# A change to a kernel

A Trainium2 kernel in raw Bass. Each change is traced through the code before it is run; then its result is given, and at the end why.

## The inputs

From the reference program:

~~~python
D_MODEL = 1024
BATCH = 1
SEQ = 256
DEPTH = 2
CHUNK = 64
D_PLE = 256
N_EVEN = (DEPTH + 1) // 2
N_ODD = DEPTH // 2
D_FF = 2816
A_HEADS = 8
A_KV_HEADS = 2
A_GROUP = A_HEADS // A_KV_HEADS
A_HEAD_DIM = 64
A_WIDTH = A_HEADS * A_HEAD_DIM
A_KV_WIDTH = A_KV_HEADS * A_HEAD_DIM
A_WINDOW = 128
A_PREV_CHUNKS = A_WINDOW // CHUNK
B_WIDTH = 512
B_BLOCKS = 8
B_BLOCK = B_WIDTH // B_BLOCKS
B_CONV = 4
RG_C = 8.0
AB_PROJ = A_WIDTH + 2 * A_KV_WIDTH + 2 * B_WIDTH
C_HEADS = 8
C_HEAD_DIM = 128
C_WIDTH = C_HEADS * C_HEAD_DIM
C_CONV = 4
C_PROJ = 4 * C_WIDTH + 2 * C_HEADS
DN_ALPHA = (2.0 * DEPTH) ** 0.25
DN_BETA = (8.0 * DEPTH) ** -0.25
LN_EPS = 1e-5
NORM_EPS = 1e-6
NEG = -1e30
GRID_W = 64
CTX_LEN = 256
HEAD_DIM = 64
A_GROUP_2 = A_HEADS // A_KV_HEADS
B_HEADS = 8
NA_ROWS = 8
NA_COLS = 16
Q_BLOCK = 128
ROPE_THETA = 10000.0
MLA_HEADS = 16
MLA_Q_LORA = 768
MLA_KV_LORA = 256
MLA_NOPE_DIM = 64
MLA_ROPE_DIM = 32
MLA_V_DIM = 64
CONV_WIDTH = 3
N_MOD = 6
EPS = 1e-6
def setup_inputs(seed=0):
    out = dict(first_inputs(seed))
    for name, value in second_inputs(seed + 1).items():
        if name != "x":
            out[name + "_2"] = value
    return out
def setup_inputs(seed=0):
    import zlib
    import numpy as np
    out = dict(_drawn_inputs(seed))
    spreads = {}
    factors = {'ple_bg': 8.0,
     'a_sinks': 8.0,
     'b_conv_b': 5.25,
     'b_ba': 8.0,
     'b_bx': 8.0,
     'c_norm_g': 8.0,
     'ctx_2': 5.83,
     'l0_q_gain_2': 8.0,
     'l0_k_gain_2': 8.0,
     'l0_rpb_2': 27.446,
     'l0_ln1_b_2': 2.795,
     'l0_conv_b_2': 8.0,
     'l0_ln2_b_2': 2.795,
     'l1_cq_gain_2': 8.0,
     'l1_ckv_gain_2': 8.0,
     'l1_w_uq_2': 5.629,
     'l1_ln1_b_2': 2.929,
     'l1_conv_b_2': 36.611,
     'l1_ln2_b_2': 2.867}
    for name, (base, spread) in spreads.items():
        noise = np.random.default_rng([zlib.crc32(name.encode()), seed]).standard_normal(out[name].shape)
        drawn = base * np.exp(spread * noise) if base else spread * noise
        out[name] = jnp.asarray(drawn.astype(out[name].dtype))
    for name, factor in factors.items():
        out[name] = (out[name] * factor).astype(out[name].dtype)
    return out
~~~

## The kernel

This version passes the check below. Parts that the changes do not touch are left out, as marked.

~~~python
from contextlib import ExitStack
import numpy as np
import concourse.bass as bass
from concourse import mybir
F32 = mybir.dt.float32
F32R = mybir.dt.float32r
ACT = mybir.ActivationFunctionType
ALU = mybir.AluOpType
AX = mybir.AxisListType
P = 128
D = 1024
KC = D // P
# ... lines 13 to 53 left out
CONSTS = [("ident", 128), ("mean", 128), ("ones", 128), ("mean64", 128), ("rot", 128),
# ... lines 55 to 86 left out
def _plan():
    raw = ffn = proj = 0
    for name, count in SECTIONS:
# ... lines 90 to 139 left out
        j0 = sum(1 for section, _ in AT if section == name)
# ... lines 141 to 153 left out
                FREED.append(("scored", 2 * (j + 1) if name == "alibi" else 12 + 4 * (j + 1)))
            else:
                raw += RAW[name][j]
                FREED.append(("raw", raw))
    first, last, both = TILE0["c_k"], TILE0["c_out"] + 8, TILE0["l0"]
    turn = {"ffn1_1": 0, "ffn2_1": 4, "l1": 0}
    gate = TILE0["ple_g_1"]
    for i in range(len(TILES)):
        name = max((k for k in reversed(TILE0) if TILE0[k] <= i), key=TILE0.get)
        if name == "ple_g_1":
            BUF.append((4, 5, 2, 3, 4, 5, 0, 1)[i - gate])
        elif first <= i < last:
            BUF.append((i - first) % 4)
        elif both <= i < both + 7 * NPAIR:
            BUF.append((i - both) % 4)
        else:
            BUF.append((i - TILE0[name] + turn[name]) % NB if name in turn else i % NB)
        PREV.append(max((j for j in range(i) if BUF[j] == BUF[i]), default=None))
NB = 6
_plan()
LNS = ["ffn1_0", "ab", "ffn2_0", "ffn1_1", "c", "ffn2_1", "l0_1x", "l0_1c", "l0_2x", "l0_2c", "l1_1", "l1_2"]
Z0 = {"ffn1_0": 0, "ab": 8, "ffn2_0": 16, "ffn1_1": 24, "c": 32, "ffn2_1": 40, "l0_1x": 48, "l0_1c": 56, "l0_2": 64,
      "l1_1": 80, "l1_2": 88}
LN_HALF = {"l0_1c": 1, "l0_2c": 1}
LN_BANKS = {"l0_1c": (0, 1), "l0_2x": (0, 1)}
# ... lines 179 to 186 stand in the diff
X_MADE = ["ffn1_0", "ffn1_1"]
LN_AB = {"ffn2_0": ("ab", 2), "ffn2_1": ("c", 10)}
X_AFTER = {"ffn1_0": "ab", "ab": "ffn2_0", "ffn2_0": "ple0", "ffn1_1": "c", "c": "ffn2_1", "ffn2_1": "ple1",
           "l0_1x": "l0_x", "l0_1c": "l0_c", "l1_1": "l1"}
FFN_LN = {"ffn1_0": "ffn1_0", "ffn2_0": "ffn2_0", "ffn1_1": "ffn1_1", "ffn2_1": "ffn2_1", "l1": "l1_2"}
ZIN = {k: i + 1 for i, k in enumerate(["ffn1_0", "ab", "ffn2_0", "ffn1_1", "c", "ffn2_1", "even", "l0_x", "l0_c",
                                       "odd", "l1"])}
XSPLITS = ["ffn1_0", "ab", "ab2", "ffn2_0", "ple0", "ffn1_1", "c", "c2", "ffn2_1", "ple1", "l0_x", "l0_c", "l1"]
ATT = [("ab", 8), ("e", 32), ("f", 16), ("m", 32)]
ATT0 = {"ab": 0, "e": 4, "f": 20, "m": 28}
class Steps:
    def __init__(self, sem, names):
        self.sem, self.names, self.done = sem, list(names), 0
    def __call__(self, name):
        assert self.names[self.done] == name, (self.names[self.done], name)
        self.done += 1
        return self.sem, 1
    def at(self, name):
        return self.sem, self.names.index(name) + 1
    def end(self):
        return self.sem, len(self.names)
def build_program(nc, wstream, params, consts, xin, cin, pin, wab, crow, out):
    with ExitStack() as top:
        pe, act, dve, pool, sp = nc.tensor, nc.scalar, nc.vector, nc.gpsimd, nc.sync
        sem = lambda name: top.enter_context(nc.semaphore(name))
# ... lines 212 to 231 left out
        Z = put("Z", [2, KC, T])
# ... lines 233 to 247 left out
        hT, sg, cg = (put(n, [4, T], over=("hsc", 4096 * i)) for i, n in enumerate(("hT", "sg", "cg")))
# ... lines 249 to 257 left out
        ps = top.enter_context(nc.psum_tensor("ps", [P, 8, 512], F32))
        def const(name):
            return CN[:, CCOL[name]:CCOL[name] + dict(CONSTS)[name]]
        def pcol(name, i=0, n=1):
            return PV[:, PCOL[name] + i:PCOL[name] + i + n]
        ident, mean, ones = const("ident"), const("mean"), const("ones")
        xs2, xo = (put(n, [KC, 2, T], F32R, ("XH", at)) for n, at in (("xs2", 16384), ("xo", 0)))
        flat = lambda buf, k: buf[:, 2 * k:2 * k + 2, :].rearrange("p a n -> p (a n)")
        row = lambda b: ps[:, b, 0:T]
        four = lambda b: ps[:, b, :].rearrange("p (u n) -> p u n", u=4)
        in_params, in_x0, in_consts, in_p, in_ctx, in_wab, out_done = (
            sem(n) for n in ("in_params", "in_x_first", "in_consts", "in_p", "in_ctx", "in_wab", "out_done"))
        in_x = [in_x0] + [sem(f"in_x_pair{q}") for q in (1, 2, 3)]
        slot_loaded = [sem(f"slot_loaded{i}") for i in range(RING)]
        high_part, low_part = sem("high_part_done"), sem("low_part_done")
        proj_done, raw_done = sem("proj_tile_done"), sem("raw_tile_done")
        gate_up_done, down_done = sem("gate_up_done"), sem("down_done")
        ada_done, in_cond = sem("ada_slot_done"), [sem("in_cond_x"), sem("in_cond_ctx")]
        x_high, x_low = sem("x_high_done"), sem("x_low_done")
        in_slot0, first_high, first_low = sem("in_slot0_first_half"), sem("first_half_high"), sem("first_half_low")
        silu_done, hidden_done = sem("silu_done"), sem("hidden_done")
        hidden_high, hidden_low = sem("hidden_high_done"), sem("hidden_low_done")
        conv_mid, conv_side = sem("conv_mid_done"), sem("conv_side_done")
        z_scaled, z_done, x_done = sem("z_scaled"), sem("z_done"), sem("x_done")
        mean_done, centred, squared, var_done = (sem(n) for n in ("mean_done", "centred", "squared", "var_done"))
        ln_done, rstd_done, z_normed, eps_set = (sem(n) for n in ("ln_done", "rstd_done", "z_normed", "eps_set"))
        z_paired_pool = sem("z_paired_by_pool")
# ... lines 285 to 290 stand in the diff
        mod_ready = sem("mod_ready")
        cond_ready = [sem("cond_x_ready"), sem("cond_ctx_ready")]
        scored, maxed, exped, normed = (sem("att_" + n) for n in ("scored", "maxed", "exped", "normed"))
        transposed, p_copied, valued, o_copied = (sem("att_" + n) for n in ("transposed", "p_copied", "valued", "o_copied"))
        sp_v, sp_a = sem("softplus_vector"), sem("softplus_scalar")
        in_order_v, in_order_a = sem("vector_in_order"), sem("scalar_in_order")
        out_even, out_odd = sem("out_even_blocks"), sem("out_odd_blocks")
        count_v, count_a = [0], [0]
        signal = {"wl": low_part, "pj": proj_done, "gu": gate_up_done, "dn": down_done, "ada": ada_done,
                  "raw": raw_done, "scored": scored}
        def vdone(ins):
            count_v[0] += 1
            ins.then_inc(in_order_v, 1)
            dve.wait_ge(in_order_v, count_v[0])
        def adone(ins):
            count_a[0] += 1
            ins.then_inc(in_order_a, 1)
            act.wait_ge(in_order_a, count_a[0])
        def slot(n):
            return ring[:, n % RING, :]
        def loaded(n):
            return slot_loaded[n % RING], 16 * (n // RING + 1)
        def tile_of(i):
            n, down, half = TILES[i]
            if down:
                return slot(n).rearrange("p (j c m) -> p j c m", j=2, m=P)[:, half, :, :]
# ... lines 317 to 346 left out
        def dve_xlow(name, src):
            k = 4 * XSPLITS.index(name)
# ... lines 349 to 353 left out
        def x_split(name):
            return x_low, 4 * (XSPLITS.index(name) + 1)
        def pe_tile(i, b, parts=None, x=xs):
            w = BUF[i]
            pe.wait_ge(low_part, i + 1)
            for c in range(KC):
                if parts is not None and c % 2 == 0:
                    pe.wait_ge(x_low, parts + c // 2 + 1)
                pe.matmul(row(b), wh[:, w, c, :], x[:, c, 0, :], start=(c == 0), stop=False)
                pe.matmul(row(b), wl[:, w, c, :], x[:, c, 0, :], start=False, stop=False)
                mm = pe.matmul(row(b), wh[:, w, c, :], x[:, c, 1, :], start=False, stop=(c == KC - 1))
            mm.then_inc(proj_done, 1)
        def pe_two_tiles(i, b, b2, parts, x=xs):
            pe.wait_ge(low_part, i + 2)
            for c in range(KC):
                if c % 2 == 0:
                    pe.wait_ge(x_low, parts + c // 2 + 1)
                for k, bank in enumerate((b, b2)):
                    w = BUF[i + k]
                    pe.matmul(row(bank), wh[:, w, c, :], x[:, c, 0, :], start=(c == 0), stop=False)
                    pe.matmul(row(bank), wl[:, w, c, :], x[:, c, 0, :], start=False, stop=False)
                    mm = pe.matmul(row(bank), wh[:, w, c, :], x[:, c, 1, :], start=False, stop=(c == KC - 1))
                    if c == KC - 1:
                        mm.then_inc(proj_done, 1)
        def x_parts(name):
            return 4 * XSPLITS.index(name)
# ... lines 380 to 418 left out
            vdone(dve.tensor_tensor(m, m, bias, ALU.add))
            for part in ones_at:
                m = MOD[:, layer, 8 * part:8 * part + 8, conds]
                dve.tensor_scalar(m, m, 1.0, None, ALU.add).then_inc(mod_ready, 1)
        def dve_adaln():
            dve_plus_bias(0, slice(0, 48), slice(0, 2), (1, 4))
            dve_plus_bias(1, slice(0, 16), slice(0, 2), (1,))
        def ln_half(name):
            return LN_HALF.get(name, 0)
        def ln_banks(name):
            return LN_BANKS.get(name, (4, 5))
        def ln_scratch(name):
            if LNS.index(name) < 6:
                return H[:, 1, 0:4, :], H[:, 0, :, :]
            return ln_sum[:, :, :], ln_sq[:, :, :]
        def ln_cols(name, c):
            n, j = LN_COLS.index(name[0:4]), ln_half(name)
            return (ln_col[:, n, k, c, j:j + 1] for k in range(2))
        def x_target(name, part, c):
            if name in ("l0_1x", "l0_1c"):
                return xc[:, ln_half(name), c, part, :]
            return xs[:, c, part, :]
        def x_whole(name, c):
            if name in ("l0_1x", "l0_1c"):
                return xc_whole[:, ln_half(name), c, 1, :]
# ... lines 444 to 451 stand in the diff
                mm = pe.matmul(row(ln_banks(name)[0]), mean, ln_scratch(name)[0][:, q, :], start=(q == 0), stop=(q == 3))
            mm.then_inc(mean_done, 1)
        def pe_variance(name):
            for q in range(4):
                pe.wait_ge(squares_paired, 4 * CENTRED.index(name) + q + 1)
                mm = pe.matmul(row(ln_banks(name)[1]), mean, ln_scratch(name)[1][:, 2 * q, :], start=(q == 0),
# ... lines 458 to 476 stand in the diff
        def pe_layer_norm(name, fill=(None, None)):
            pe_moments(name)
            for work in fill:
# ... lines 480 to 492 stand in the diff
                              ALU.add).then_inc(z_paired, 1)
        def z_pair(name, q):
            return Z[:, ln_half(name), 2 * q:2 * q + 2, :]
        def spread(a):
            return a.unsqueeze(1).broadcast_to([P, 2, T])
        def dve_centre(name, q):
            if q == 0:
                dve.wait_ge(mean_done, LNS.index(name) + 1)
            z = z_pair(name, q)
            dve.tensor_tensor(z, z, spread(row(ln_banks(name)[0])), ALU.subtract).then_inc(centred, 1)
        def dve_square_pair(name, q):
            sq = ln_scratch(name)[1]
            dve.wait_ge(squared, 4 * LNS.index(name) + q + 1)
            dve.tensor_tensor(sq[:, 2 * q, :], sq[:, 2 * q, :], sq[:, 2 * q + 1, :], ALU.add
                              ).then_inc(squares_paired if name in CENTRED else two_squares, 1)
        def dve_scaled(name, q):
            if q == 0:
                dve.wait_ge(rstd_done, LNS.index(name) + 1)
            if name in MOMENTS:
                dve.wait_ge(less_mean, 4 * MOMENTS.index(name) + q + 1)
# ... lines 513 to 518 stand in the diff
        def dve_gained(name, q):
            if q == 0:
                dve.wait_ge(rstd_done, LNS.index(name) + 1)
            dve.wait_ge(less_mean, 4 * MOMENTS.index(name) + q + 1)
            for c in (2 * q, 2 * q + 1):
                z = Z[:, 0, c, :]
                dve.scalar_tensor_tensor(z, z, pcol(LN_GB[name][0], c), rstd[:, 0:T], ALU.mult,
                                         ALU.mult).then_inc(z_gained, 1)
        def dve_low_of_gained(name, q):
            dve.wait_ge(x_high, x_parts(X_AFTER[name]) + q + 1)
            dve.wait_ge(z_gained, 8 * LNS.index(name) + 2 * q + 2)
            for c in (2 * q, 2 * q + 1):
                low = dve.scalar_tensor_tensor(xs[:, c, 1, :], Z[:, 0, c, :], pcol(LN_GB[name][1], c),
                                               xs[:, c, 0, :].bitcast(F32), ALU.add, ALU.subtract)
            low.then_inc(x_low, 1)
        def dve_x(name):
            dve.wait_ge(z_gained, 8 * LNS.index(name) + 8)
            for c in range(KC):
                dve.tensor_scalar(X[:, 0, c, :], Z[:, 0, c, :], pcol(LN_GB[name][1], c), None, ALU.add).then_inc(x_done, 1)
        def dve_modulated_low(name, q):
            k = x_parts(X_AFTER[name]) // 4 - XSPLITS.index("l0_x")
            for c in (2 * q, 2 * q + 1):
                g, b = ln_cols(name, c)
                dve.wait_ge(z_normed, 4 * LN_LATE.index(name) + q + 1)
                dve.tensor_scalar(x_whole(name, c), Z[:, ln_half(name), c, :], g, b, ALU.mult,
                                  ALU.add).then_inc(low_whole, 1)
            dve.wait_ge(x_high, x_parts(X_AFTER[name]) + q + 1)
            dve.wait_ge(low_whole, 8 * k + 2 * q + 2)
            c = slice(2 * q, 2 * q + 2)
            dve.tensor_tensor(x_target(name, 1, c), x_whole(name, c), x_target(name, 0, c).bitcast(F32),
                              ALU.subtract).then_inc(x_low, 1)
        def dve_layer_norm(name, ahead=()):
            for t in ahead[0:1]:
                dve_low(t)
            for q in range(4):
                dve_centre(name, q)
            for q in range(4):
                dve_square_pair(name, q)
            for t in ahead[1:2]:
                dve_low(t)
            dve_scaled(name, 0)
            dve_scaled(name, 1)
            if name in X_AFTER:
                dve_modulated_low(name, 0)
            dve_scaled(name, 2)
            if name in X_AFTER:
                dve_modulated_low(name, 1)
            dve_scaled(name, 3)
            if name in X_AFTER:
# ... lines 568 to 577 stand in the diff
            dve_less_mean(name, 1)
            dve_less_mean(name, 2)
        def dve_norm_to_parts(name):
            dve_moments(name)
            dve_gained(name, 0)
            dve_less_mean(name, 3)
            dve_low_of_gained(name, 0)
            dve_gained(name, 1)
            dve_gained(name, 2)
            dve_low_of_gained(name, 1)
            dve_gained(name, 3)
            dve_low_of_gained(name, 2)
            dve_low_of_gained(name, 3)
        def dve_norm_to_modulated(name):
            dve_moments(name)
            dve_scaled(name, 0)
            dve_less_mean(name, 3)
            dve_modulated_low(name, 0)
            dve_scaled(name, 1)
            dve_scaled(name, 2)
            dve_modulated_low(name, 1)
            dve_scaled(name, 3)
            dve_modulated_low(name, 2)
            dve_modulated_low(name, 3)
        def act_square(name, q):
            if name in CENTRED:
                act.wait_ge(centred, 4 * CENTRED.index(name) + q + 1)
            else:
                act.wait_ge(z_done, Z0[name] + 2 * q + 2)
            act.activation(ln_scratch(name)[1][:, 2 * q:2 * q + 2, :], z_pair(name, q), ACT.Square).then_inc(squared, 1)
        def act_factor(name):
            i, eps = LNS.index(name), int(LNS.index(name) >= 6)
            if name in CENTRED:
                act.wait_ge(var_done, i + 1)
                act.activation(lnv[:, 0:T], row(ln_banks(name)[1]), ACT.Ln, bias=ln_eps[:, eps:eps + 1]).then_inc(ln_done, 1)
            else:
                act.wait_ge(var_ready, MOMENTS.index(name) + 1)
                act.activation(lnv[:, 0:T], lnv[:, 0:T], ACT.Ln, bias=ln_eps[:, eps:eps + 1]).then_inc(ln_done, 1)
            act.wait_ge(ln_done, i + 1)
            act.activation(rstd[:, 0:T], lnv[:, 0:T], ACT.Exp, scale=-0.5).then_inc(rstd_done, 1)
        def act_x_high(name, c):
            if name in LN_GB:
                act.wait_ge(z_gained, 8 * LNS.index(name) + c + 1)
                h = act.activation(xs[:, c, 0, :], Z[:, 0, c, :], ACT.Identity, bias=pcol(LN_GB[name][1], c))
            else:
                g, b = ln_cols(name, c)
                act.wait_ge(z_normed, 4 * LN_LATE.index(name) + c // 2 + 1)
                h = act.activation(x_target(name, 0, c), Z[:, ln_half(name), c, :], ACT.Identity, scale=g, bias=b)
# ... lines 626 to 633 left out
        def act_moments(name):
            for q in range(4):
                act_square(name, q)
            act.wait_ge(mean_done, LNS.index(name) + 1)
            act.activation(rstd[:, 0:T], row(4), ACT.Square).then_inc(square_of_mean, 1)
        def x_normed(name):
            return x_done, 8 * (X_MADE.index(name) + 1)
        def act_scale(name, halves=slice(0, 1)):
            if name in X_AFTER.values():
                act.wait_ge(x_high, x_parts(name) + 4)
            act.activation(Z[:, halves, :, :], X[:, halves, :, :], ACT.Copy, scale=ALPHA).then_inc(z_scaled, 1)
        def act_residual_of_gained(name, c0, c1):
# ... lines 646 to 648 left out
            for c in range(c0, c1):
                z = act.activation(Z[:, 0, c, :], Z[:, 0, c, :], ACT.Identity, scale=ALPHA, bias=ln_eps[:, at + c:at + c + 1])
            if c1 == KC:
                z.then_inc(z_scaled, 1)
        def act_residual(name, c0=0, c1=KC):
            n, j = LN_COLS.index(name[0:4]), ln_half(name)
# ... lines 655 to 659 left out
            for c in range(c0, c1):
                z = act.activation(Z[:, j, c, :], Z[:, j, c, :], ACT.Identity, scale=ln_res[:, n, 0, c:c + 1],
# ... lines 662 to 778 left out
        def dve_ffn(f, name, src, coef, conv=None, ahead=0, after=(), beside=None):
# ... lines 780 to 800 left out
                dve.tensor_tensor(hT[:, k, :], sg[:, k, :], up, ALU.mult).then_inc(hidden_done, 1)
                dve.wait_ge(hidden_high, n + 1)
                dve.tensor_tensor(hl[:, t % 2, :], hT[:, k, :], hh[:, t % 2, :].bitcast(F32),
                                  ALU.subtract).then_inc(hidden_low, 1)
            for i in range(ahead if f else 2, 5):
                dve_low(i0 + i)
            hidden(0)
            dve_low(i0 + 5)
            for t in range(1, NT):
                if t + 1 < NT:
                    dve_low(i0 + 3 * t + 3)
                    dve_low(i0 + 3 * t + 4)
                else:
                    for i in after:
                        dve_low(i)
                hidden(t)
                if t + 1 < NT:
                    dve_low(i0 + 3 * t + 5)
                if f < 4 and (t + 1) // 2 in ADA_PAIRS:
                    dve_ada_both(f, t + 1 - 2 * ADA_PAIRS.start)
                if beside and t == 1:
                    beside()
            dve.wait_ge(z_scaled, ZIN[name])
            for c in range(KC):
                if c % 2 == 0:
                    dve.wait_ge(*((down_bank, 3 * min(f, 4) + c // 2 + 1) if c < 6 else
# ... lines 827 to 834 stand in the diff
                if t % per_slot == 0:
                    pe.wait_ge(*loaded(n))
                w = slot(n)[:, 0:kc * per_slot * M].rearrange("p (c m) -> p c m", c=kc)
                at, b = (t % per_slot) * M, bank(t)
                for c in range(kc):
                    mm = pe.matmul(ps[0:M, b, 0:N], w[:, c, at:at + M], rhs(c), start=(c == 0), stop=(c == kc - 1))
                mm.then_inc(raw_done, 1)
        def pe_tokens(w, kc, lhs, n_tt, cols, bank):
            for tt in range(n_tt):
                b = bank(tt)
                for c in range(kc):
                    mm = pe.matmul(ps[:, b, 0:cols], lhs(c, tt), w[:, c, :], start=(c == 0), stop=(c == kc - 1))
                mm.then_inc(raw_done, 1)
        def raw_tile(section, t):
            return raw_done, RAW0[section] + t + 1
        def dve_softplus(use, src, sign, dst, tmp, tmp2):
            vdone(dve.tensor_scalar(dst, src, sign, None, ALU.mult))
            vdone(dve.tensor_scalar(tmp, dst, -1.0, None, ALU.mult))
            dve.tensor_tensor(tmp, tmp, dst, ALU.min).then_inc(sp_v, 1)
            dve.wait_ge(sp_a, 2 * use + 1)
            dve.tensor_scalar(tmp2, tmp2, 1.0, None, ALU.add).then_inc(sp_v, 1)
            dve.wait_ge(sp_a, 2 * use + 2)
            vdone(dve.tensor_scalar(dst, dst, 0.0, None, ALU.max))
            vdone(dve.tensor_tensor(dst, dst, tmp, ALU.add))
        def act_softplus(use, tmp, tmp2):
# ... lines 860 to 976 left out
        ab_xb, ab_bg = put("ab_xb", [4, T], over=("Z", 8192)), put("ab_bg", [4, T], over=("Z", 12288))
        ab_tr, ab_ti = put("ab_tr", [4, T], over=("H", 8192)), put("ab_ti", [4, T], over=("H", 12288))
        ab_bx = put("ab_bx", [4, T + 3], over=("H", 0))
        ab_la, ab_a, ab_m1 = (put(n, [4, T], over=("hsc", 4096 * i)) for i, n in enumerate(("ab_la", "ab_a", "ab_m1")))
        ab_nsink = ab_cols[:, 0:8]
        ab_hba, ab_hbx, ab_sp, ab_e1, ab_c4, ab_e2 = (ab_cols[:, 8 + 4 * j:12 + 4 * j] for j in range(6))
        ab_pb = [put(f"ab_pb{j}", [1024], over=(b, at)) for j, (b, at) in enumerate((("xs", 0), ("xs", 4096), ("H", 0)))]
# ... lines 984 to 1006 left out
        att_ab = dict(name="ab", n=4, G=4, scores=ab_scores, pb=ab_pb, pt=ab_pt,
# ... lines 1008 to 1010 left out
        def pe_mixer_ab():
# ... lines 1012 to 1018 left out
            pe_two_tiles(t0, 0, 1, x_parts("ab"))
# ... lines 1020 to 1036 left out
            for n in range(KC):
                i, c = TILE0["ab_out"] + n, (n + 4) % KC
                pe.wait_ge(x_low, 4 * XSPLITS.index("ab2") + n // 2 + 1)
# ... lines 1040 to 1050 left out
        def act_mixer_ab():
# ... lines 1052 to 1056 left out
            act_scale("ab")
            for t in range(12):
# ... lines 1059 to 1065 left out
                if t >= 8:
                    act.wait_ge(*tile_done(t0 + t))
                    act.activation(ab_q[:, t - 8, :], row(t % 4), ACT.Copy, scale=0.125).then_inc(ab_out_a, 1)
# ... lines 1069 to 1083 left out
            act.activation(ab_k[:, :], row(0), ACT.Copy).then_inc(ab_out_a, 1)
# ... lines 1085 to 1109 left out
        def dve_mixer_ab():
# ... lines 1111 to 1131 left out
            for t in range(12):
# ... lines 1133 to 1138 left out
                if t < 8:
                    dve.wait_ge(*tile_done(t0 + t))
                    dst = ab_bx[:, t, 3:T + 3] if t < 4 else ab_bg[:, t - 4, :]
                    dve.tensor_copy(dst, row(t % 4)).then_inc(ab_out_v, 1)
# ... lines 1143 to 1162 left out
            t1, k = TILE0["ab_out"], 4 * XSPLITS.index("ab2")
# ... lines 1164 to 1169 left out
            for t in range(4):
                s = dve.tensor_tensor_scan(ab_tr[:, t, :], ab_a[:, t, :], ab_m1[:, t, :], 0.0, ALU.mult, ALU.add)
            vdone(s)
            def recurrence_out():
                dve.scalar_tensor_tensor(z, bg, 0.5, tr, ALU.mult, ALU.mult).then_inc(*lru_v("y"))
            def y_low(n, q):
                c = slice(2 * q, 2 * q + 2)
                dve.wait_ge(x_high, k + n + 1)
                dve.tensor_tensor(xs[:, c, 1, :], ab_y[:, c, :], xs[:, c, 0, :].bitcast(F32),
                                  ALU.subtract).then_inc(x_low, 1)
            def recurrence_low():
                y_low(0, 2)
                y_low(1, 3)
            idle = lambda: None
            dve_attention(att_ab, beside=[recurrence_out, idle, recurrence_low, idle, lambda: dve_low(t1 + 2),
                                   lambda: dve_low(t1 + 3)])
            for q in range(2):
                y_low(2 + q, q)
                dve_low(t1 + 4 + 2 * q)
                dve_low(t1 + 5 + 2 * q)
            for i in tiles("ffn2_0"):
                dve_low(i)
            dve.wait_ge(z_scaled, ZIN["ab"])
            for c in range(KC):
                if c % 2 == 0:
# ... lines 1195 to 1202 stand in the diff
            if section in SPLIT:
                dve.wait_ge(*tile_done(TILE0[section] + t))
            else:
                dve.wait_ge(*raw_tile(section, 8 * half + t))
            z = Z[:, half, t, :]
            dve.scalar_tensor_tensor(z, row(t % 4), coef, z, ALU.mult, ALU.add).then_inc(z_done, 1)
        ple_th = put("ple_th", [8, T], over=("Z", 8192))
        ple_pp = put("ple_pp", [8, T], over=("free", 512))
        ple_hb = put("ple_hb", [2, 8], over=("free", 0))
        ple_sum = sem("ple_summed")
        PLE_BANK = (2, 3, 0, 1)
        def pe_ple_proj(i, part):
            n = AT[f"ple_p_{i}", 0]
            if part == 0:
                pe.wait_ge(*loaded(n))
            w = slot(n).rearrange("p (c m) -> p c m", c=2)
            for t in range(4 * part, 4 * part + 4):
                for c in range(2):
                    mm = pe.matmul(ps[:, (6, 7, 0, 1)[t // 2], (t % 2) * T:(t % 2 + 1) * T], w[:, c, t * P:(t + 1) * P],
                                   PT_[:, i, c, :], start=(c == 0), stop=(c == 1), skip_group_check=True)
                mm.then_inc(raw_done, 1)
        def act_ple_proj(i, part):
            for k in (2 * part, 2 * part + 1):
                act.wait_ge(*raw_tile(f"ple_p_{i}", 2 * k + 1))
                act.activation(flat(ple_pp, k), ps[:, (6, 7, 0, 1)[k], :], ACT.Copy, scale=0.5).then_inc(ple_proj, 1)
# ... lines 1228 to 1234 left out
        def act_ple(i):
# ... lines 1236 to 1245 left out
            for t in range(8):
                act.wait_ge(*tile_done(t0 + t))
                act.activation(ple_th[:, t, :], row(PLE_BANK[t % 4]), ACT.Tanh, scale=0.5,
# ... lines 1249 to 1265 left out
        def dve_ple(i):
# ... lines 1267 to 1276 left out
            dve.wait_ge(z_gained, 8 * LNS.index(name) + 8)
            if i == 1:
                dve_adaln()
            for t in range(8):
# ... lines 1281 to 1286 left out
                dve.scalar_tensor_tensor(X[:, 0, t, :], Z[:, 0, t, :], pcol(LN_GB[name][1], t), ple_th[:, t, :], ALU.add,
# ... lines 1288 to 1324 left out
        c_q, c_k, c_v = (put(n, [8, T], over=(b, 8192)) for n, b in (("c_q", "X"), ("c_k", "Z"), ("c_v", "H")))
# ... lines 1326 to 1331 left out
        LT, Y, PT1 = (put(n, [2, 8, CH], over=("hsc", 4096 * i)) for i, n in enumerate(("c_LT", "c_Y", "c_PT1")))
        E, M, Tm, L64 = L, P0, PT1, LT
        S = [None, put("c_S1", [8, P], over=("big", 40960)), put("c_S2", [8, P], over=("big", 45056)),
             put("c_S3", [8, P], over=("hsc", 0))]
# ... lines 1336 to 1353 left out
        c_gate_p = Steps(sem("c_gate_tensor"), ["cum", "D0", "D1"] + [f"eg{n}" for n in range(4)] + ["sum"])
# ... lines 1355 to 1360 left out
        both = lambda *names: [(n, g) for n in names for g in G2]
# ... lines 1362 to 1378 left out
        c_o_a = Steps(sem("c_out_scalar"), [f"sq{c}" for c in range(4)] + [x for c in range(4) for x in (f"ln{c}", f"rn{c}")])
        c_o_v = Steps(sem("c_out_vector"), [f"r{c}" for c in range(4)] + [f"z{n}" for n in range(4)])
        def pe_mixer_c():
# ... lines 1382 to 1419 left out
            def weights_w(g):
                for h in range(8):
                    for k, r in enumerate(RS):
# ... lines 1423 to 1467 left out
            def mean_of_squares(c, b):
                pe.wait_ge(c_qsq, 4)
                pe.wait_ge(*c_o_a.at(f"sq{c}"))
# ... lines 1471 to 1500 left out
            for n, r in enumerate(RS):
# ... lines 1502 to 1505 left out
            for n, r in enumerate(RS):
# ... lines 1507 to 1516 left out
            k_squares(range(4, 8)).then_inc(*c_gate_p("sum"))
# ... lines 1518 to 1606 left out
        def act_mixer_c():
            t0 = TILE0["c_k"]
            def tap(t):
                act.wait_ge(*tile_done(t0 + t))
                act.activation(c_tile(t), row(t % 2), ACT.Copy, scale=pcol("c_cw", 72 + c_channel(t))).then_inc(c_tap, 1)
# ... lines 1612 to 1621 left out
            def square_o(c, b):
                act.wait_ge(*c_o_p.at(f"o{c}"))
                act.activation(o_sq[:, c, :, :], heads_of(b), ACT.Square, scale=P ** -0.5).then_inc(*c_o_a(f"sq{c}"))
# ... lines 1625 to 1684 left out
            act.wait_ge(*c_gate_p.at("sum"))
# ... lines 1686 to 1744 left out
            for k, r in enumerate(RS):
# ... lines 1746 to 1749 left out
            def z_tile(t):
                act.wait_ge(*tile_done(t0 + 24 + t))
                act.activation(c_z[:, t, :], row(C_LATE.get(24 + t, t % 2)), ACT.Silu).then_inc(c_z_a, 1)
# ... lines 1753 to 1799 left out
        def dve_mixer_c():
            t0 = TILE0["c_k"]
            def convolve(t):
                x, y = row(t % 2), c_tile(t)
# ... lines 1804 to 1866 left out
            def o_low(k):
                dve.wait_ge(x_high, 4 * XSPLITS.index("c2") + k + 1)
# ... lines 1869 to 1991 left out
            for k, r in enumerate(RS):
# ... lines 1993 to 2030 left out
            for t in range(8):
                dve_add_branch("c_out", "c", t, 1.0)
                if t % 2:
                    dve_pair("c", t // 2)
# ... lines 2035 to 2038 left out
        e_qA, e_qB, e_kB, e_vB = (put("e_" + n, s, over=("big", 8192 * i)) for i, (n, s) in enumerate(
# ... lines 2040 to 2317 left out
        f_hidden = [put(f"f_hidden{k}", [n, 2, T], over=(b, at)) for k, (n, b, at) in enumerate(
# ... lines 2319 to 2324 left out
        F0, G0 = TILE0["l0"], NT * FFNS.index("l0")
# ... lines 2326 to 2474 left out
        def act_modulated(name, c):
            g, b = ln_cols(name, c)
            act.wait_ge(z_normed, 4 * LN_LATE.index(name) + c // 2 + 1)
            act.activation(H[:, ln_half(name), c, :], Z[:, ln_half(name), c, :], ACT.Identity, scale=g,
                           bias=b).then_inc(h_made, 1)
        def dve_last_branch(j, o):
            y = ps[:, o, j * T:(j + 1) * T] if o < 4 else ps[:, 4 + 2 * j + (o - 4) // 2, (o % 2) * T:(o % 2 + 1) * T]
            z = Z[:, j, o, :]
            dve.scalar_tensor_tensor(z, y, MOD[:, 0, 40 + o, j:j + 1], z, ALU.mult, ALU.add).then_inc(z_done, 1)
        def dve_both_ffn():
            def branch(j, t):
                name = ("l0_1x", "l0_1c")[j]
                dve_add_branch("l0_out", name, t, MOD[:, 0, 16 + t, j:j + 1], j)
                if t % 2:
                    dve_pair(name, t // 2)
# ... lines 2490 to 2496 left out
            for q in range(4):
                dve_square_pair("l0_1x", q)
# ... lines 2499 to 2570 left out
            for m in range(1, 2 * NPAIR):
# ... lines 2572 to 2581 left out
                if m in (5, 6):
                    dve_pair("l0_2x", m - 5, z + 2 * (m - 4))
                k = m - NPAIR
                if k == 0:
# ... lines 2586 to 2588 left out
                    dve_pair("l0_2x", 2, z + 10)
# ... lines 2590 to 2592 left out
                    dve_pair("l0_2x", 3, z + 12)
# ... lines 2594 to 2596 left out
                if k in (3, 4):
                    dve_square_pair("l0_2x", 2 * k - 6)
                    dve_square_pair("l0_2x", 2 * k - 5)
                if 6 <= k < 10:
                    dve_scaled("l0_2x", k - 6)
            dve_pair("l0_2c", 0, z + 6)
            dve_pair("l0_2c", 1, z + 8)
# ... lines 2604 to 2606 left out
            dve_pair("l0_2c", 2, z + 14)
# ... lines 2608 to 2610 left out
            dve_pair("l0_2c", 3, z + 16)
# ... lines 2612 to 2644 left out
        m_wh = [put(f"m_wh{n}", [SLOT], F32R, at) for n, at in enumerate(
# ... lines 2646 to 2684 left out
        def pe_odd_mixer():
            pe.wait_ge(h_made, KC)
            half, both = lambda c: H[:, 0, c, :], lambda c: H[:, :, c, :]
            def total(sq, n, N, b, name):
                for c in range(n):
                    mm = pe.matmul(ps[:, b, 0:N], ones, sq[:, c, :], start=(c == 0), stop=(c == n - 1))
# ... lines 2691 to 2769 left out
        def act_odd_mixer():
# ... lines 2771 to 2776 left out
            for t in range(6):
                act.wait_ge(raw_done, R_IN + t + 1)
                act.activation(m_cq_sq[:, t, :], row(t % 4), ACT.Square)
                act.activation(m_cq[:, t, :], row(t % 4), ACT.Copy).then_inc(*m_a(f"cq{t}"))
# ... lines 2781 to 2809 left out
            for t in range(4):
                act.wait_ge(*raw_tile("l1_uq", 8 + t))
                act.activation(m_qr[:, t, :], row(t % 4), ACT.Copy, scale=m_scale).then_inc(*m_a(f"qr{t}"))
# ... lines 2813 to 2826 left out
        def dve_odd_mixer():
            dve_layer_norm("l0_2c")
            for c in range(KC):
                g, b = ln_cols("l0_2c", c)
                dve.wait_ge(z_normed, 4 * LN_LATE.index("l0_2c") + c // 2 + 1)
                dve.tensor_scalar(H[:, 1, c, :], Z[:, 1, c, :], g, b, ALU.mult, ALU.add).then_inc(h_made, 1)
            for i, (name, dst, N, n, gain) in enumerate((("cq", m_cq, T, 6, "cq_gain"),
                                                         ("ckv", m_ckv, 2 * T, 2, "ckv_gain"))):
                dve.wait_ge(*m_p.at(f"sum{i}"))
# ... lines 2836 to 2894 left out
            for t in range(8):
# ... lines 2896 to 2898 left out
                if t % 2:
                    dve_pair("l1_1", t // 2)
        def tiles(section):
            return TILE0[section], TILE0[section] + 1
        def pe_program():
            fill = (lambda: pe_busy(9, 6), None)
            for i in range(2):
# ... lines 2906 to 2911 left out
                pe_layer_norm(("ab", "c")[i], fill)
# ... lines 2913 to 2920 left out
            pe_layer_norm("l1_2")
        def act_program():
# ... lines 2923 to 2926 left out
            act_layer_norm("ab")
# ... lines 2928 to 2947 left out
            act_moments("l1_2")
            act_factor("l1_2")
            for c in range(0, KC, 2):
                act.wait_ge(z_normed, 4 * LN_LATE.index("l1_2") + c // 2 + 1)
                act.activation(X[:, 0, c, :], Z[:, 0, c, :], ACT.Identity, scale=pcol("l1_ln2g", c),
                               bias=pcol("l1_ln2b", c)).then_inc(out_even, 1)
        def dve_program():
            dve.memset(ln_eps[:, 0:1], 1e-5)
            dve.memset(ln_eps[:, 1:2], 1e-6).then_inc(eps_set, 1)
            def scaled_biases():
                dve.wait_ge(in_params, 16)
                for name, at in LN_AB.values():
                    dve.tensor_scalar(ln_eps[:, at:at + KC], pcol(LN_GB[name][1], 0, KC), ALPHA, None, ALU.mult
                                      ).then_inc(eps_set, 1)
            half = lambda c: 0.5
            dve_ffn(0, "ffn1_0", X[:, 0], half, after=tiles("ab_in"), beside=scaled_biases)
            dve.wait_ge(in_consts, 16)
            dve_norm_to_parts("ffn1_0")
            dve_mixer_ab()
            dve_norm_to_parts("ab")
            dve_ffn(1, "ffn2_0", None, half, ahead=2, after=tiles("ple_g_0"))
            dve_norm_to_parts("ffn2_0")
            dve_ple(0)
            dve_ffn(2, "ffn1_1", X[:, 0], half, ahead=4, after=tiles("c_k"))
            dve_norm_to_parts("ffn1_1")
            dve_mixer_c()
            dve_norm_to_parts("c")
            dve_ffn(3, "ffn2_1", None, half, ahead=2, after=tiles("ple_g_1"))
            dve_norm_to_parts("ffn2_1")
            dve_ple(1)
            dve_even_mixer()
            dve_both_ffn()
            dve_odd_mixer()
            dve_norm_to_modulated("l1_1")
            dve_ffn(5, "l1", None, lambda c: MOD[:, 1, 40 + c, 0:1], conv=1, ahead=2)
            dve_moments("l1_2")
            dve_less_mean("l1_2", 3)
            for q in range(4):
                c = 2 * q + 1
                dve_scaled("l1_2", q)
                dve.wait_ge(z_normed, 4 * LN_LATE.index("l1_2") + q + 1)
# ... lines 2989 to 3001 stand in the diff
                if q % 2:
                    half = slice(SLOT // 2 * (q // 2), SLOT // 2 * (q // 2 + 1))
                    src = wstream[bass.ds(LOADS[0], 1), :, half].rearrange("a p n -> p (a n)")
                    sp.dma_start(slot(0)[:, half], src).then_inc(slot_loaded[0] if q == 3 else in_slot0, 16)
            for n, r in enumerate(LOADS):
                if n == 0:
                    continue
                if n >= RING:
                    name, value = FREED[n - RING]
                    sp.wait_ge(signal[name], value)
                src = wstream[bass.ds(r, 1), :, :].rearrange("a p n -> p (a n)")
                sp.dma_start(slot(n), src).then_inc(slot_loaded[n % RING], 16)
            for q in range(4):
                sp.wait_ge(out_even, q + 1)
                sp.wait_ge(out_odd, q + 1)
                sp.dma_start(out[:, 2 * q:2 * q + 2, :], X[:, 0, 2 * q:2 * q + 2, :]).then_inc(out_done, 16)
            sp.wait_ge(out_done, 64)
        pe_program()
        act_program()
        dve_program()
        pool_program()
        sp_program()
def _features(w):
    return w.reshape(w.shape[0] // P, P, w.shape[1]).transpose(1, 0, 2)
def _slots(dst, w, width):
# ... lines 3027 to 3068 left out
def _consts():
# ... lines 3070 to 3076 left out
    put("mean", np.full((P, P), 1.0 / D))
# ... lines 3078 to 3095 left out
def _layout(x):
# ... lines 3097 to 3160 left out
    both = np.stack([x["c_2"][0], x["c_ctx_2"]])
# ... lines 3162 to 3166 left out
    for which, name in enumerate(("b_wa", "b_wx")):
# ... lines 3168 to 3184 left out
~~~

## The check

Each version is built for the chip and then run in the instruction-level simulator with its race detector on. The run must end, and the outputs must be finite and agree with the reference within bounds. A version can fail by a data race, a semaphore race, a deadlock, NaN or inf, wrong values, a read of memory that it has not written, or a refusal by the build. The simulator fills memory that was never written with NaN and refuses most reads of bytes that still belong to an earlier tile.

## Change 1, to the kernel above

~~~diff
--- before.py
+++ after.py
@@ -179,8 +179,11 @@
 LN_LATE = LNS[6:]
 C_LATE = {31: 5}
 POOLED = ["ffn1_0", "ab", "ffn2_0", "ffn1_1", "ffn2_1", "l1_2"]
-PAIR0 = {name: sum(1 if k in POOLED else 4 for k in LNS[0:i]) for i, name in enumerate(LNS)}
+PAIR0 = {name: sum(2 if k in POOLED else 4 for k in LNS[0:i]) for i, name in enumerate(LNS)}
 MOMENTS = LNS[0:6] + LNS[10:12]
+POOL_SQUARES = {name: 2 if name in POOLED else 3 for name in MOMENTS}
+SQUARE0 = {name: sum(POOL_SQUARES[k] for k in MOMENTS[0:i]) for i, name in enumerate(MOMENTS)}
+TWO0 = {name: sum(4 - POOL_SQUARES[k] for k in MOMENTS[0:i]) for i, name in enumerate(MOMENTS)}
 CENTRED = LNS[6:10]
 LN_GB = {name: (f"ln_g{k // 3}{k % 3}", f"ln_b{k // 3}{k % 3}") for k, name in enumerate(LNS[0:6])}
 LN_COLS = ["l0_1", "l0_2", "l1_1"]
@@ -285,6 +288,7 @@
         z_paired, squares_paired, down_bank = sem("z_paired"), sem("squares_paired"), sem("down_bank_done")
         ab_bank = sem("ab_out_bank_done")
         ln_cols_made, h_made, low_whole = sem("ln_columns_made"), sem("h_made"), sem("low_whole")
+        squares_pooled = sem("two_squares_summed_by_pool")
         two_squares, square_of_mean, var_ready, less_mean, z_gained = (
             sem(n) for n in ("two_squares_summed", "square_of_mean", "variance_ready", "less_mean", "z_gained"))
         ple_proj, ple_gate, x_ple, ple_bias = (sem(n) for n in ("ple_proj", "ple_gate", "x_ple", "ple_bias"))
@@ -444,8 +448,12 @@
             return xs_whole[:, c, 1, :]
         def paired(name, q):
             if name in POOLED:
-                return (z_paired_pool, 3 * POOLED.index(name) + q + 1) if q < 3 else (z_paired, PAIR0[name] + 1)
+                return (z_paired_pool, 2 * POOLED.index(name) + q + 1) if q < 2 else (z_paired, PAIR0[name] + q - 1)
             return z_paired, PAIR0[name] + q + 1
+        def squares(name, q):
+            if q < POOL_SQUARES[name]:
+                return squares_pooled, SQUARE0[name] + q + 1
+            return two_squares, TWO0[name] + q - POOL_SQUARES[name] + 1
         def pe_mean(name):
             for q in range(4):
                 pe.wait_ge(*paired(name, q))
@@ -458,19 +466,21 @@
                                stop=(q == 3))
             mm.then_inc(var_done, 1)
         def pe_moments(name):
-            i, (sums, sq) = LNS.index(name), ln_scratch(name)
-            for q in range(4):
+            sums, sq = ln_scratch(name)
+            def sum_of_pair(q):
                 pe.wait_ge(*paired(name, q))
-                mm = pe.matmul(row(4), mean, sums[:, q, :], start=(q == 0), stop=(q == 3))
-                if q < 2:
-                    pe.wait_ge(squared, 4 * i + q + 1)
-                    for c in (2 * q, 2 * q + 1):
-                        pe.matmul(row(5), mean, sq[:, c, :], start=(c == 0), stop=False)
-            mm.then_inc(mean_done, 1)
-            for q in (2, 3):
-                pe.wait_ge(two_squares, 2 * MOMENTS.index(name) + q - 1)
-                mm = pe.matmul(row(5), mean, sq[:, 2 * q, :], start=False, stop=(q == 3))
-            mm.then_inc(var_done, 1)
+                return pe.matmul(row(4), mean, sums[:, q, :], start=(q == 0), stop=(q == 3))
+            def sum_of_squares(q):
+                pe.wait_ge(*squares(name, q))
+                return pe.matmul(row(5), mean, sq[:, 2 * q, :], start=(q == 0), stop=(q == 3))
+            sum_of_pair(0)
+            sum_of_pair(1)
+            sum_of_squares(0)
+            sum_of_pair(2)
+            sum_of_pair(3).then_inc(mean_done, 1)
+            sum_of_squares(1)
+            sum_of_squares(2)
+            sum_of_squares(3).then_inc(var_done, 1)
         def pe_busy(n, b):
             for _ in range(n):
                 pe.matmul(row(b), ident, CN[:, CCOL["cosA"]:CCOL["cosA"] + T], start=True, stop=True, skip_group_check=True)
@@ -480,13 +490,16 @@
                 if work:
                     work()
         def pool_pairs(name):
-            for q in range(3):
+            sums, sq = ln_scratch(name)
+            for q in range(2 if name in POOLED else 0):
                 pool.wait_ge(z_done, Z0[name] + 2 * q + 2)
-                pool.tensor_tensor(ln_scratch(name)[0][:, q, :], Z[:, 0, 2 * q, :], Z[:, 0, 2 * q + 1, :],
+                pool.tensor_tensor(sums[:, q, :], Z[:, 0, 2 * q, :], Z[:, 0, 2 * q + 1, :],
                                    ALU.add).then_inc(z_paired_pool, 1)
+            for q in range(POOL_SQUARES[name]):
+                pool.wait_ge(squared, 4 * LNS.index(name) + q + 1)
+                pool.tensor_tensor(sq[:, 2 * q, :], sq[:, 2 * q, :], sq[:, 2 * q + 1, :],
+                                   ALU.add).then_inc(squares_pooled, 1)
         def dve_pair(name, q, count=None):
-            if name in POOLED and q < 3:
-                return
             j = ln_half(name)
             dve.wait_ge(z_done, Z0[name] + 2 * q + 2 if count is None else count)
             dve.tensor_tensor(ln_scratch(name)[0][:, q, :], Z[:, j, 2 * q, :], Z[:, j, 2 * q + 1, :],
@@ -513,6 +526,10 @@
             z = z_pair(name, q)
             dve.tensor_tensor(z, z, spread(rstd[:, 0:T]), ALU.mult).then_inc(z_normed, 1)
         def dve_less_mean(name, q):
+            if q == 0:
+                dve.wait_ge(square_of_mean, MOMENTS.index(name) + 1)
+                if name in POOLED:
+                    dve.wait_ge(z_paired_pool, 2 * POOLED.index(name) + 2)
             dve.wait_ge(squared, 4 * LNS.index(name) + q + 1)
             z = z_pair(name, q)
             dve.tensor_tensor(z, z, spread(row(4)), ALU.subtract).then_inc(less_mean, 1)
@@ -568,10 +585,8 @@
                 dve_modulated_low(name, 2)
                 dve_modulated_low(name, 3)
         def dve_moments(name):
-            i = MOMENTS.index(name)
-            dve_square_pair(name, 2)
-            dve_square_pair(name, 3)
-            dve.wait_ge(square_of_mean, i + 1)
+            for q in range(POOL_SQUARES[name], 4):
+                dve_square_pair(name, q)
             dve_less_mean(name, 0)
             dve.wait_ge(var_done, LNS.index(name) + 1)
             dve.tensor_tensor(lnv[:, 0:T], row(5), rstd[:, 0:T], ALU.subtract).then_inc(var_ready, 1)
@@ -827,8 +842,8 @@
                                   (down_done, NT * (min(f, 4) + 1))))
                 y, z = ps[:, c // 2, (c % 2) * T:(c % 2 + 1) * T], Z[:, 0, c, :]
                 dve.scalar_tensor_tensor(z, y, coef(c), z, ALU.mult, ALU.add).then_inc(z_done, 1)
-                if c % 2 and name in FFN_LN:
-                    dve_pair(FFN_LN[name], c // 2)
+            for q in (2, 3) if name in FFN_LN else ():
+                dve_pair(FFN_LN[name], q)
         def pe_raw_tiles(section, first, n_tiles, kc, rhs, N, bank, per_slot=2, M=P):
             for t in range(n_tiles):
                 n = AT[section, first + t // per_slot]
@@ -1195,8 +1210,8 @@
                     dve.wait_ge(*((ab_bank, c // 2 + 1) if c < 6 else tile_done(t1 + 7)))
                 zc = Z[:, 0, c, :]
                 dve.tensor_tensor(zc, zc, ps[:, c // 2, (c % 2) * T:(c % 2 + 1) * T], ALU.add).then_inc(z_done, 1)
-                if c % 2:
-                    dve_pair("ab", c // 2)
+            for q in (2, 3):
+                dve_pair("ab", q)
         def dve_add_branch(section, name, t, coef, half=0):
             if t == 0:
                 dve.wait_ge(z_scaled, ZIN[{"l0_1x": "even", "l0_1c": "even", "l1_1": "odd"}.get(name, name)])
@@ -2989,13 +3004,14 @@
                 dve.tensor_scalar(X[:, 0, c, :], Z[:, 0, c, :], pcol("l1_ln2g", c), pcol("l1_ln2b", c), ALU.mult,
                                   ALU.add).then_inc(out_odd, 1)
         def pool_program():
-            for name in POOLED[:-1]:
+            for name in MOMENTS[:-2]:
                 pool_pairs(name)
             pool.wait_ge(*m_v_.at("k_rope"))
             for h in range(0, MLA_H, 4):
                 pool.tensor_copy(m_k[NOPE:NOPE + ROPE, h:h + 4, :],
                                  m_kr[0:ROPE, :].unsqueeze(1).broadcast_to([ROPE, 4, 2 * T])).then_inc(k_spread, 1)
-            pool_pairs(POOLED[-1])
+            for name in MOMENTS[-2:]:
+                pool_pairs(name)
         def sp_program():
             for q in range(4):
                 sp.dma_start(X[:, 0, 2 * q:2 * q + 2, :], xin[:, 2 * q:2 * q + 2, :]).then_inc(in_x[q], 16)
~~~

### Trace

1. The hunks, in order.
- Tables: `PAIR0` weighs a pooled name 2; new `POOL_SQUARES`, `SQUARE0`, `TWO0`.
- New semaphore `squares_pooled`.
- `paired`: GpSimd makes q 0,1, VectorE q 2,3; new `squares`.
- `pe_moments`: banks 4 and 5, four matmuls each, reordered; waits on `squared` go.
- `pool_pairs`: two pair sums into `sums`, plus in-place sums in `sq`; `dve_pair` loses its early return.
- `dve_less_mean`: at q 0 waits on `square_of_mean` and `z_paired_pool`.
- `dve_moments`: squares pairs from `POOL_SQUARES[name]` to 3.
- `dve_ffn`, `dve_mixer_ab`: `dve_pair` for q 2,3 after the loop.
- `pool_program`: runs over `MOMENTS`.

2. Tables. `MOMENTS` = ffn1_0, ab, ffn2_0, ffn1_1, c, ffn2_1, l1_1, l1_2. `POOL_SQUARES` = 2,2,2,2,3,2,3,2. `SQUARE0` = 0,2,4,6,8,11,13,16; total 18. `TWO0` = 0,2,4,6,8,9,11,12; total 14. `PAIR0` over `LNS` = 0,2,4,6,8,12,14,18,22,26,30,34; total 36.

3. `z_paired`. Does VectorE increment as `PAIR0` counts? `dve_ffn` gives 2 for each name in `FFN_LN` (ffn1_0, ffn2_0, ffn1_1, ffn2_1, and l1 as l1_2), all pooled. "ab" gives 2. "c", "l1_1" and the l0 names call `dve_pair` four times each, and the removed return never applied to them. In program order: 2,4,6,8, c to 12, ffn2_1 to 14, l0 names to 30, l1_1 to 34, l1_2 to 36. Waits: ffn1_0 q 2 gives 0+2−1 = 1, q 3 gives 2; c q 0 gives 9; l1_2 q 3 gives 34+2 = 36. All match. Some l0 lines are left out; the diff leaves them alone.

4. `z_paired_pool`: 2 increments per pooled name, 0 for c and l1_1. Waits 2·index+q+1: ffn1_0 1,2; ffn2_1 (index 4) 9,10; l1_2 11,12. `pool_program` visits pooled names in `POOLED` order, so the values belong to the right sums.

5. `squares_pooled` and `two_squares`. GpSimd order is `MOMENTS[:-2]`, the `m_k` copies, l1_1, l1_2, which is `MOMENTS` order. For c the waits are 9,10,11 on `squares_pooled`, then `two_squares` 8+1 = 9; VectorE made 8 before and makes one (q 3). For l1_2: 17,18, then 13,14. `CENTRED` names increment `squares_paired` instead. Each semaphore has a single producing engine.

6. The `squared` wait in `pool_pairs` is `4 * LNS.index(name) + q + 1`, the expression `dve_square_pair` uses: c q 2 gives 19, l1_1 q 0 gives 41. It covers `act_square`'s write of `sq[:, 2q:2q+2, :]`, so both inputs are written before the read. Every operand is SBUF (`H` or `ln_sq`), none PSUM, so GpSimd may take them.

7. Neighbours on GpSimd. The Trainium skill, "GPSIMD Engine Reference", says consecutive Pool instructions are no barrier between cores, the hazard being a read of partitions another core just wrote. Consecutive adds touch disjoint column blocks: `sums[q]`, then `sq[0:2]`, `sq[2:4]`, `sq[4:6]`. For the first six names `sums` is `H[:, 1, 0:4]` and `sq` is `H[:, 0]`, disjoint. No add reads its predecessor's output.

8. Values. Bank 5 now sums `sq[0]`, `sq[2]`, `sq[4]`, `sq[6]`, each a pair sum, `start` at q 0 and `stop` at q 3; all eight chunks count once. Bank 4 is unchanged in content. The two groups interleave in different banks, so one `start` does not clear the other's bits.

9. Does `dve_less_mean` overwrite `Z` while GpSimd still reads it? GpSimd reads `Z[0..3]` in its two pair sums. The new wait on `z_paired_pool` at 2·index+2 precedes q 0, and q 1 follows it on the same queue. ScalarE's read of pair q is covered by the `squared` wait. VectorE's own `dve_pair(2)`, `dve_pair(3)` read `Z[4..7]`: `square_of_mean` follows `mean_done`, which follows PE's waits on `paired(name, 2)` and `(name, 3)`. That chain completes those reads before any subtraction.

10. The moved `square_of_mean` wait. It now sits after the square pairs, still before the first read of `row(4)`, and before `lnv = row(5) − rstd`, which follows `dve_less_mean(name, 0)`. ScalarE's read of bank 4 has finished when VectorE reads it. `MOMENTS.index` is valid, as the printed callers of `dve_less_mean` all pass `MOMENTS` names.

11. Bank 4 against PE writes: `mean_done` rides on `sum_of_pair(3)`, the last write; later matmuls go to bank 5, read only after `var_done` on `sum_of_squares(3)`. The first bank 5 write formerly followed `squared` and pair 0; it now follows pair 1 and `squares_pooled`, itself behind `squared`. The write is later, with every old ordering kept transitively.

12. Overwriting of scratch by the moved `dve_pair`. `sums[2]` was written by GpSimd behind `z_done` Z0+6; VectorE now writes it behind the same count. `sums[3]` keeps Z0+8. The waits also cover VectorE's read of its own `Z` writes: ffn1_0 6 and 8, ab 14 and 16, l1_2 94 and 96, reached as the loop issues all eight first. GpSimd's `sq` writes come after ScalarE's write to the same bytes, so they add no earlier touch. Later users of `sq`: PE's `var_done` follows all GpSimd adds, and VectorE waits on it in `dve_moments`; ScalarE reaches it through `var_ready`.

13. Can a cycle form? ffn1_0: VectorE makes `z_done` 1..8, pairs 2,3. GpSimd needs `z_done` 2,4, then `squared` 1,2. ScalarE's squares need only `z_done`; it then waits `mean_done`. PE before `mean_done` needs pool pairs, `squares_pooled` 1 and `z_paired` 1,2, none behind `mean_done`. VectorE squares pairs 2,3 before its `square_of_mean` wait, so `two_squares` arrives. For c: PE needs `squares_pooled` 9 before `mean_done`, from `squared` 17, free of PE's later work.

14. GpSimd order around `k_rope`. Squares of c and ffn2_1 precede it; `k_rope` comes in `dve_odd_mixer`, later on VectorE than both norms. l1_1 follows the copies, and `dve_norm_to_modulated("l1_1")` follows `dve_odd_mixer`. The lines of `act_layer_norm` are left out; the `squared` count for these names is already relied on by `dve_less_mean` with the same index.

15. One extra semaphore; the full total cannot be formed, since many lines are left out. No buffer grows.

16. Every count agrees, and no race or cycle was traced. The riskiest new access is GpSimd's in-place add on `sq` between ScalarE's write and PE's read; `pool.wait_ge(squared, 4 * LNS.index(name) + q + 1)` closes the front and `pe.wait_ge(*squares(name, q))` the back. The overwrite of `Z` is closed by the new `z_paired_pool` wait. The forecast is a pass.

Verdict before the run: it passes the check (chance of passing: 85 in 100).

### Result

The version passed the check. It also gave the right result on a Trainium2 chip.

## Why change 1 passed

A near version failed with a data race:

~~~text
PsumBankConflict: PSUM bank conflict (core 0): DVE READ(ps) and the earlier Activation READ(ps) both use PSUM bank 4, partitions 0-31, and nothing orders them: the earlier instruction is Activation instruction #131 and engine DVE is only synchronized with Activation instructions through #130.
Prior Instruction I-16786 : ACT Activation wait:S[mean_done]>=1 out=[dt.float32@rstd_69_set:[[512, 128], [1, 256]]] in=[dt.float32@ps_set+2048:[[4096, 128], [1, 256]], 0, 1, 0] func=ActivationFunctionType.Square  update:S[square_of_mean]++1
[cut]
~~~

From that version to this one:

~~~diff
--- before.py
+++ after.py
@@ -528,5 +528,5 @@
         def dve_less_mean(name, q):
             if q == 0:
-                dve.wait_ge(mean_done, LNS.index(name) + 1)
+                dve.wait_ge(square_of_mean, MOMENTS.index(name) + 1)
                 if name in POOLED:
                     dve.wait_ge(z_paired_pool, 2 * POOLED.index(name) + 2)
@@ -589,13 +589,12 @@
                 dve_square_pair(name, q)
             dve_less_mean(name, 0)
-            dve_less_mean(name, 1)
-            dve.wait_ge(square_of_mean, MOMENTS.index(name) + 1)
             dve.wait_ge(var_done, LNS.index(name) + 1)
             dve.tensor_tensor(lnv[:, 0:T], row(5), rstd[:, 0:T], ALU.subtract).then_inc(var_ready, 1)
+            dve_less_mean(name, 1)
             dve_less_mean(name, 2)
-            dve_less_mean(name, 3)
         def dve_norm_to_parts(name):
             dve_moments(name)
             dve_gained(name, 0)
+            dve_less_mean(name, 3)
             dve_low_of_gained(name, 0)
             dve_gained(name, 1)
@@ -608,4 +607,5 @@
             dve_moments(name)
             dve_scaled(name, 0)
+            dve_less_mean(name, 3)
             dve_modulated_low(name, 0)
             dve_scaled(name, 1)
@@ -2997,4 +2997,5 @@
             dve_ffn(5, "l1", None, lambda c: MOD[:, 1, 40 + c, 0:1], conv=1, ahead=2)
             dve_moments("l1_2")
+            dve_less_mean("l1_2", 3)
             for q in range(4):
                 c = 2 * q + 1
~~~

The sharpest place is PSUM bank 4, which ScalarE and VectorE both read after the mean lands. `act_moments` waits on `mean_done`, then runs `act.activation(rstd[:, 0:T], row(4), ACT.Square).then_inc(square_of_mean, 1)`; `dve_less_mean` reads `spread(row(4))`. The Trainium skill, "PSUM — Partial Sum Buffer", states that two engines on one bank and quadrant at once collide, reads against reads included. The message applies the same rule.

The near version opened `dve_less_mean` with `dve.wait_ge(mean_done, LNS.index(name) + 1)` and waited on `square_of_mean` only after `dve_less_mean(name, 1)`. That wait orders VectorE behind TensorE's write, but it releases ScalarE at the same count, so the two readers were unordered. The message names the earlier one, I-16786, the Square with `wait:S[mean_done]>=1`, which is ffn1_0; the VectorE reader is likely `dve_less_mean("ffn1_0", 0)`.

This version has `dve.wait_ge(square_of_mean, MOMENTS.index(name) + 1)` at q 0, values 1 to 8. The increment rides on the Square itself, so ScalarE's read has completed, and q 1 to 3 follow on the VectorE queue. Since the Square follows `mean_done`, the wait also covers TensorE's write. Before the change, the same wait stood in `dve_moments` directly ahead of `dve_less_mean(name, 0)` and protected the bank there.

The trace in hindsight. Step 10 decided it: the moved `square_of_mean` wait still precedes VectorE's first read of `row(4)`, the order whose loss failed the near version. It did not name the read-against-read bank rule. Recounted, `SQUARE0` (total 18), `TWO0` (14) and `PAIR0` (36) agree. Step 10's "It now sits after the square pairs" is true but is no change: the wait followed both `dve_square_pair` calls before the change too, so its place in the queue is unchanged. Steps 3 and 14 rested on left-out lines (the l0 `branch` calls that run `dve_pair`, `act_layer_norm`, the `k_rope` increment), and step 15 formed no semaphore total; the build and the finished run settle those doubts.

To carry over. When a wait ahead of a PSUM read is moved or swapped for the producer's semaphore, list the other engines that read the same bank and check that the new wait orders the readers against each other, not only against the matmul.
